# A change to a kernel

A Trainium2 kernel in raw Bass. Each change is traced through the code before it is run; then its result is given, and at the end why.

## The inputs

From the reference program:

~~~python
D_MODEL = 1024
BATCH = 1
SEQ = 256
DEPTH = 2
N_MIXERS = 3
HEAD_DIM = 64
DIFF_HEADS = D_MODEL // (2 * HEAD_DIM)
ATTN_QBLOCK = 128
DIL_HEADS = D_MODEL // HEAD_DIM
DIL_PATTERNS = ((128, 1), (512, 4), (2048, 16))
DIL_QBLOCK = 64
RWKV_HEADS = D_MODEL // HEAD_DIM
DECAY_LORA = 64
AAA_LORA = 64
GATE_LORA = 128
MEM_LEN = 256
XATT_HEADS = 4
D_FF = 2816
CONV_WIDTH = 3
ALPHA = (2 * DEPTH) ** 0.25
BETA = (8 * DEPTH) ** -0.25
LN_EPS = 1e-5
GN_EPS = 64e-5
NEG_INF = -1e30
N_A = len(range(0, DEPTH, N_MIXERS))
N_B = len(range(1, DEPTH, N_MIXERS))
N_C = len(range(2, DEPTH, N_MIXERS))
GRID_W = 64
CTX_LEN = 256
N_MIXERS_2 = 2
EPS = 1e-6
SSD_EXPAND = 2
D_INNER = SSD_EXPAND * D_MODEL
SSD_HEADDIM = 64
SSD_HEADS = D_INNER // SSD_HEADDIM
SSD_GROUPS = 8
SSD_HPG = SSD_HEADS // SSD_GROUPS
SSD_STATE = 128
SSD_CONV_K = 5
SSD_CHUNK = 64
SSD_GN = SSD_GROUPS * SSD_STATE
SSD_CONV_DIM = D_INNER + 2 * SSD_GN
SSD_PROJ_DIM = D_INNER + SSD_CONV_DIM + 2 * SSD_HEADS
def setup_inputs(seed=0):
    out = dict(first_inputs(seed))
    for name, value in second_inputs(seed + 1).items():
        if name != "x":
            out[name + "_2"] = value
    return out
def setup_inputs(seed=0):
    import zlib
    import numpy as np
    out = dict(_drawn_inputs(seed))
    spreads = {}
    factors = {'diff_lambda': 5.956, 'ssd_d_skip_2': 8.0}
    for name, (base, spread) in spreads.items():
        noise = np.random.default_rng([zlib.crc32(name.encode()), seed]).standard_normal(out[name].shape)
        drawn = base * np.exp(spread * noise) if base else spread * noise
        out[name] = jnp.asarray(drawn.astype(out[name].dtype))
    for name, factor in factors.items():
        out[name] = (out[name] * factor).astype(out[name].dtype)
    return out
~~~

## The kernel

This version passes the check below. Parts that the changes do not touch are left out, as marked.

~~~python
import math
from contextlib import ExitStack, contextmanager
import concourse.bass as bass
import numpy as np
from concourse import mybir
F32 = mybir.dt.float32
F32R = mybir.dt.float32r
I32 = mybir.dt.int32
ALU = mybir.AluOpType
ACT = mybir.ActivationFunctionType
AX = mybir.AxisListType
P = 128
D = 1024
T = 256
NT = T // P
KC = D // P
SLAB = 2048
RING = 4
# ... lines 19 to 33 left out
SH = 32
SG = 8
# ... lines 36 to 95 left out
NPT = _at
# ... lines 97 to 103 left out
MORE_SEMS = ["in_ctx", "in_wdt", "mod_ready", "n_ready", "abs_ready", "e_ready", "dA_ready",
             "cum_ready", "ean_ready", "cact_ready", "conv_done", "xw_ready", "dec_ready",
             "m_ready", "m_used", "v_ready", "row_used", "out_ready", "qscale_ready",
# ... lines 107 to 118 left out
        step = self.per.get(key, 0)
# ... lines 120 to 137 left out
    def took(self, name, k=1):
        return self.up(("took", name), k)
# ... lines 140 to 145 left out
def build(nc, slabs, x_in, xT_in, memT_in, ctx_in, pt_in, row_in, ln_in, wdt_in, out):
    with ExitStack() as ctx:
        def sb(name, shape, dt=F32):
            return ctx.enter_context(nc.sbuf_tensor(name, shape, dt))
# ... lines 150 to 153 left out
        S = {name: ctx.enter_context(nc.semaphore(name)) for name in SEMS}
        landed = [ctx.enter_context(nc.semaphore(f"slab_landed{s}")) for s in range(RING)]
        aside_landed = [ctx.enter_context(nc.semaphore(f"aside_landed{s}")) for s in range(2)]
        full = {r: [ctx.enter_context(nc.semaphore(f"full_{r}{b}")) for b in range(8)]
                for r in ("act", "dve")}
        free = {r: [ctx.enter_context(nc.semaphore(f"free_{r}{b}")) for b in range(8)]
                for r in ("act", "dve")}
# ... lines 161 to 186 stand in the diff
            n = int(np.prod(dims))
            assert at + n <= 28672, (at, dims)
# ... lines 189 to 238 left out
        goT = tri[:, :, :, :].rearrange("p a b c -> p (a b c)").rearrange("p (a b) -> p a b", a=8)
# ... lines 240 to 244 left out
        head_kept = tri[:, 3, 1, :]
        def sc_at(k, place):
            return sc_in[:, 32 * k + 30 - 2 * place:32 * k + 62 - 2 * place]
# ... lines 248 to 253 left out
        def part(name, at, *dims):
            return nc.alloc_sbuf_tensor_at(name, [P, *dims], F32R, offset=at)
        w_lo = part("w_lo", ring_at, RING, SLAB)
        w_hi = part("w_hi", arena_at + 4 * 20496, RING, SLAB)
        x_hi = part("x_hi", arena_at + 4 * 18432, KC, T)
        x_lo = part("x_lo", tri_at, KC, T)
        m_hi = part("m_hi", arena_at + 4 * 6144, KC, T)
        m_lo = part("m_lo", arena_at + 4 * 8192, KC, T)
        h_hi = part("h_hi", arena_at, FC, T)
        h_lo = part("h_lo", arena_at + 4 * FC * T, FC, T)
# ... lines 264 to 266 left out
        block = ctx.enter_context(nc.Block())
# ... lines 268 to 271 left out
        bT = cut(10240, SG, T)
        cT = cut(12288, SG, T)
        h0T = cut(14336, SG, 512)
# ... lines 275 to 277 left out
        xn2 = cut(23040, NT, D)
        cpre = cut(23040, 4, 512)
        cact = cut(25088, 4, 512)
# ... lines 281 to 284 left out
        wdt2 = part("wdt2", dist_at, KC, P)
        s_hi = part("s_hi", arena_at + 4 * 14336, 2, KC, T)
        s_lo = part("s_lo", xt2_at, KC, 2 * T)
        w_half = [part(f"w_half{at}", arena_at + 4 * at, KC, P)
# ... lines 289 to 295 stand in the diff
            s = (FIRST["sxb"] + c // 2) % RING
            return t[:, s, :].rearrange("p (k c) -> p k c", k=KC)[:, :, (c % 2) * P:(c % 2 + 1) * P]
        seg = cut(22528, 2, 768)
        mT = [cut(24064, 768), cut(24832, 768), lnrow[:, 1, 0:768],
              tri[:, 2:4, :, :].rearrange("p a b c -> p (a b c)")[:, 0:768]]
        cea = [xT[:, 2 * i:2 * i + 2, :] for i in range(4)]
        ea = [dist[:, i, :].rearrange("p (d t) -> p d t", d=2) for i in range(2)]
# ... lines 303 to 308 left out
        acT = part("acT", arena_at + 4 * 28032, T)
# ... lines 310 to 312 left out
        pair_sum = part("pair_sum", arena_at + 4 * 28480, 64)
# ... lines 314 to 326 left out
        def mod_col(layer, part, c, s):
            return mod[:, layer, part, c, s:s + 1]
        modA_v = modA.rearrange("p (c s) -> p c s", s=2)
        def modulation(v, L, layer):
            v.wait_ge(full["dve"][4], L.filled(4))
            rows_of = lambda l: mod[:, l, :, :, :].rearrange("p a c s -> p (a c) s")
            bias = lambda l: pt[:, PT[f"ada_b{l}"]].unsqueeze(2).to_broadcast([P, 48, 2])
            if layer:
                v.tensor_tensor(rows_of(0)[:, 44:48, :],
                                bank[4][:, 96:104].rearrange("p (a s) -> p a s", s=2),
                                bias(0)[:, 44:48, :], ALU.add).then_inc(S["mod_late"], 1)
                v.wait_ge(S["mod_late"], L.own("mod_late"))
                ins = mod_rows(v, 4, 128, LATE_ADA[0], len(LATE_ADA))
            else:
                ins = v.tensor_tensor(rows_of(0)[:, 0:44, :],
                                      bank[4][:, 0:88].rearrange("p (a s) -> p a s", s=2),
                                      bias(0)[:, 0:44, :], ALU.add)
            ins.then_inc(free["dve"][4], 1)
            v.wait_ge(free["dve"][4], L.freed(4))
        def mod_rows(v, b, at, first, n):
            dst = mod[:, 1, :, :, :].rearrange("p a c s -> p (a c) s")[:, 2 * first:2 * (first + n), :]
            bias = pt[:, PT["ada_b1"]][:, 2 * first:2 * (first + n)]
            return v.tensor_tensor(
                dst.rearrange("p (u c) s -> p u c s", c=2),
                bank[b][:, at:at + 64].rearrange("p (c u s) -> p u c s", c=2, u=16)[:, 0:n, :, :],
                bias.rearrange("p (u c) -> p u c", c=2).unsqueeze(3).to_broadcast([P, n, 2, 2]),
                ALU.add)
# ... lines 354 to 357 left out
        def more_pool(pool, L, rstd, ln_rows, lo, los):
            def lo_half(c):
                pool.wait_ge(S["hi_ready"], L.took("hi_ready"))
                pool.tensor_tensor(half_slab(w_lo, c), half_slab(ring, c), half_of(c)[:, :, :].bitcast(F32),
                                   ALU.subtract).then_inc(S["lo_ready"], 1)
            def lo_swo(j):
                s = (FIRST["swo"] + j) % RING
                for h in range(2):
                    c = slice(h * SLAB // 2, (h + 1) * SLAB // 2)
                    pool.wait_ge(S["hi_ready"], L.took("hi_ready"))
                    pool.tensor_tensor(w_lo[:, s, c], ring[:, s, c], w_swo[j % 4][:, c].bitcast(F32),
                                       ALU.subtract).then_inc(S["lo_ready"], 1)
            def bias_load(k):
                pool.dma_start(lnrow[:, 1:2, :], ln_in[:, k:k + 1, :].to_broadcast([P, 1, D])
# ... lines 372 to 378 left out
            pool.memset(tri[:, :, :, :], 1.0).then_inc(S["g_step"], 1)
            pool.wait_ge(S["g_step"], L.own("g_step"))
            for m, (op, sign) in enumerate([(ALU.is_ge, 1), (ALU.is_ge, -1),
                                            (ALU.is_gt, 1), (ALU.is_gt, -1)]):
                pool.affine_select(out=tri[:, m, :, :], in_=tri[:, m, :, :], compare_op=op,
# ... lines 384 to 390 left out
            def add_squares(g):
                pool.wait_ge(S["yy_ready"], g + 1)
                pool.tensor_tensor(ssq.rearrange("p (c t) -> p c t", c=2),
                                   ssq.rearrange("p (c t) -> p c t", c=2), ring_z[g % 2], ALU.add) \
                    .then_inc(S["ssq_ready"], 1)
                pool.wait_ge(S["ssq_ready"], L.own("ssq_ready"))
# ... lines 397 to 412 stand in the diff
            rstd()
            pool.wait_ge(S["x_split"], marks["split0"])
# ... lines 415 to 441 left out
        def more_vector(v, L, step, network, split_x, by_chunks, norm_stats, norm_scale):
            def row_var(tt):
                v.wait_ge(S["sq_ready"], L.took("sq_ready", 2))
                v.tensor_reduce(st_var, sq_eps[:, tt:tt + 1, :].to_broadcast([P, 2, 3]), AX.X,
                                ALU.add).then_inc(S["var_ready"], 1)
# ... lines 447 to 469 left out
            def gains(layer, part, name):
                g = pt[:, PT[name]].unsqueeze(2).to_broadcast([P, KC, 2])
                v.scalar_tensor_tensor(out=modA_v, in0=mod[:, layer, part, :, :], scalar=1.0,
                                       in1=g, op0=ALU.add, op1=ALU.mult).then_inc(S["mod_ready"], 1)
# ... lines 474 to 524 left out
            def rms_var(acc2, width):
                v.tensor_scalar(var2, acc2, 1.0 / width, EPS, ALU.mult, ALU.add) \
# ... lines 527 to 553 left out
            rms_var(sq[:, 1, 0:1].to_broadcast([P, NT]), D)
            norm_scale(1)
            v.wait_ge(S["rstd_ready"], L.took("rstd_ready"))
            rms_scale(xn2, x, 0)
            v.wait_ge(S["sq_ready"], L.took("sq_ready"))
            rms_var(sq[:, 1, 1:2].to_broadcast([P, NT]), D)
            v.wait_ge(S["rstd_ready"], L.took("rstd_ready"))
            rms_scale(xn2, x, 1)
# ... lines 562 to 570 left out
                half_of_rows = slice(h * 64, (h + 1) * 64)
                step(v.tensor_copy(dcol[half_of_rows, :], skip[half_of_rows, h, :]))
# ... lines 573 to 580 stand in the diff
                                ALU.add).then_inc(free["dve"][7], 1)
                v.wait_ge(free["dve"][7], L.freed(7))
                step(v.tensor_scalar(m, u, 0.0, None, ALU.max))
# ... lines 584 to 598 stand in the diff
                                            op1=ALU.add))
                v.scalar_tensor_tensor(out=dA, in0=dtn, scalar=-1.0,
                                       in1=expA.unsqueeze(1).to_broadcast([P, 4, 64]),
                                       op0=ALU.mult, op1=ALU.mult).then_inc(S["dA_ready"], 1)
                v.wait_ge(S["dA_ready"], L.own("dA_ready"))
# ... lines 604 to 619 left out
            def taps(dst, src, n, j):
# ... lines 621 to 623 left out
                for k in (0, 1, 3, 4):
                    o = k - 2
                    lo, hi = max(0, -o), T - max(0, o)
                    ins = v.scalar_tensor_tensor(out=d3[:, :, lo:hi], in0=s3[:, :, lo + o:hi + o],
                                                 scalar=pt[:, scw + k * 32 + j:scw + k * 32 + j + 1],
                                                 in1=d3[:, :, lo:hi], op0=ALU.mult, op1=ALU.add)
                    if k < 4:
# ... lines 631 to 639 stand in the diff
                taps(cpre[:, b, :], bank[b][:, :], 2, j).then_inc(free["dve"][b], 1)
                v.wait_ge(free["dve"][b], L.freed(b))
            for b in range(4, 8):
                v.wait_ge(free["act"][b], marks["xs"][b])
            def states(g):
                if g >= 4:
                    v.wait_ge(free["act"][4 + g % 4], marks["states"][4 + g % 4] + g // 4)
                for d in range(2):
                    wv = wend[:, :, 32 * d + 4 * g:32 * d + 4 * g + 4].unsqueeze(3) \
                        .to_broadcast([P, NT, 4, 64])
                    ins = v.tensor_tensor(
                        xw[g % 4][:, 2 * d:2 * d + 2, :].rearrange("p t (h e) -> p t h e", h=4),
                        heads4(xs_ctx[:, :, g * 256:(g + 1) * 256]), wv, ALU.mult)
                    if d == 0:
                        step(ins)
                    else:
                        ins.then_inc(S["xw_ready"], 1)
# ... lines 657 to 665 stand in the diff
                    ins = taps(cpre[:, j, part], bank[j][:, part], 1, 24 + 2 * j + c)
                    if c == 0:
# ... lines 668 to 675 stand in the diff
                v.wait_ge(full["dve"][6], L.filled(6))
                for d in range(2):
                    w = dtn[:, 2:4, 32 * d + 4 * g:32 * d + 4 * g + 4].unsqueeze(3) \
                        .to_broadcast([P, NT, 4, 64])
# ... lines 680 to 686 left out
            def masked_scores(g):
                v.wait_ge(S["g_off"], L.took("g_off"))
                for d in range(2):
                    ins = v.tensor_tensor(
                        gT[:, g % 2, 384 * d:384 * (d + 1)].rearrange("p (a b) -> p a b", a=3)[:, 0:3:2, :],
                        bank[2][:, :].rearrange("p (a b) -> p a b", a=4)[:, 0:4:3, :],
                        tri[:, d, 0, 0:P].unsqueeze(1).to_broadcast([P, 2, P]), ALU.mult)
# ... lines 694 to 697 left out
            def bounded(q):
# ... lines 699 to 701 left out
                v.tensor_tensor(seg[:, b, :].rearrange("p (d a c) -> p d a c", d=2, a=3)[:, :, 0:3:2, :],
                                bank[b][:, :].rearrange("p (d a c) -> p d a c", d=2, a=2),
                                own_sum.to_broadcast([P, 2, NT, P]), ALU.min) \
                    .then_inc(S["min_ready"], 1)
                v.wait_ge(S["min_ready"], L.own("min_ready"))
            def head(q):
# ... lines 708 to 711 left out
                step(v.tensor_tensor(cea[q % 4], ea[q % 2],
                                     cT[:, g, :].unsqueeze(1).to_broadcast([P, 2, T]), ALU.mult))
                v.wait_ge(free["act"][q % 2], marks["heads_act"][q % 2] + q // 2 + 1)
                v.tensor_tensor(mT[q % 4], seg[:, q % 2, :], gT[:, g % 2, :], ALU.mult) \
                    .then_inc(S["m_ready"], 1)
                v.wait_ge(S["m_ready"], L.own("m_ready"))
            def combine(g):
                b, y = 4 + g % 2, ring_y[g % 2]
                v.wait_ge(full["dve"][b], L.filled(b))
                for c in range(2):
                    ins = v.scalar_tensor_tensor(out=y[:, c, :], in0=xsT[:, 2 * g + c, :],
                                                 scalar=dcol[:, 2 * g + c:2 * g + c + 1],
                                                 in1=bank[b][:, c * T:(c + 1) * T],
                                                 op0=ALU.mult, op1=ALU.add)
# ... lines 726 to 732 left out
            def split_y(g):
                v.wait_ge(S["y_hi"], L.took("y_hi"))
                snw = PT["snw"].start + 2 * g
                for c in range(2):
                    ins = v.scalar_tensor_tensor(
                        out=yT_lo[:, 2 * g + c, :], in0=ring_y[g % 2][:, c, :],
                        scalar=pt[:, snw + c:snw + c + 1], in1=yT_hi[:, 2 * g + c, :].bitcast(F32),
# ... lines 740 to 814 left out
            v.tensor_scalar(var2, conv_var, 0.0, EPS, ALU.max, ALU.add).then_inc(S["var_ready"], 1)
# ... lines 816 to 872 left out
        def more_scalar(a, L, copy_out, proj_T, proj_N, x_to_T, network, hi):
# ... lines 874 to 887 left out
            def modulated(dst, layer, part, s):
                mod_out(dst, lambda k: modA_v[:, k, s:s + 1],
                        lambda k: mod_col(layer, part, k, s))
            def hi_half(c):
                g = FIRST["sxb"] + c // 2
                a.wait_ge(landed[g % RING], 16 * (g // RING + 1))
                a.activation(half_of(c)[:, :, :], half_slab(ring, c), ACT.Copy) \
                    .then_inc(S["hi_ready"], 1)
            def hi_swo(j):
                g = FIRST["swo"] + j
                a.wait_ge(landed[g % RING], 16 * (g // RING + 1))
                for h in range(2):
                    c = slice(h * SLAB // 2, (h + 1) * SLAB // 2)
                    a.activation(w_swo[j % 4][:, c], ring[:, g % RING, c], ACT.Copy) \
                        .then_inc(S["hi_ready"], 1)
            def first_tap(dst, src, j):
                scw, scb = PT["scw"].start + 64 + j, PT["scb"].start + j
                return a.activation(dst, src, ACT.Identity, scale=pt[:, scw:scw + 1],
                                    bias=pt[:, scb:scb + 1])
# ... lines 907 to 917 left out
            for j in range(24 + 2):
# ... lines 919 to 924 left out
                if j == 3:
                    a.wait_ge(S["abs_ready"], L.took("abs_ready"))
                    a.activation(tmp[5], tmp[4], ACT.Exp, scale=-1.0).then_inc(S["e_ready"], 1)
                if j >= 2:
# ... lines 929 to 932 left out
                                 bank[b][:, 0:256].rearrange("p (n c) -> p n c", n=2))
# ... lines 934 to 940 stand in the diff
                    a.wait_ge(free["dve"][j % 4], marks["conv"][j % 4] + j // 4 + 1)
                    a.activation(cact[:, j % 4, 0:T], cpre[:, j % 4, 0:T], ACT.Silu) \
# ... lines 943 to 949 stand in the diff
                    first_tap(cpre[:, j, part], bank[j][:, part], 24 + 2 * j + c) \
# ... lines 951 to 954 left out
                a.wait_ge(free["dve"][j], marks["conv"][j] + 7)
# ... lines 956 to 963 stand in the diff
                snw = PT["snw"].start + 2 * g
                for c in range(2):
                    a.activation(yT_hi[:, 2 * g + c, :], ring_y[g % 2][:, c, :], ACT.Copy,
                                 scale=pt[:, snw + c:snw + c + 1]) \
# ... lines 968 to 980 left out
            def decays(q):
                b = q % 2
                a.wait_ge(S["min_ready"], L.took("min_ready"))
                if q >= 2:
                    a.wait_ge(S["m_ready"], q - 1)
# ... lines 986 to 998 left out
            for q in range(SH + 4):
# ... lines 1000 to 1002 left out
                if q < SH:
                    decays(q)
                if j == 3 and g + 1 < SG:
# ... lines 1006 to 1018 stand in the diff
            for j in range(4, 8):
                hi_swo(j)
# ... lines 1021 to 1027 left out
            def tile_out(layer, part, tt, q):
                b = 4 + 2 * tt + q
                a.wait_ge(full["act"][b], L.filled(b))
                for c in range(4):
                    k = 4 * q + c
                    ins = a.activation(xT[:, k, tt * P:(tt + 1) * P], bank[b][:, c * P:(c + 1) * P],
                                       ACT.Identity, scale=modA_v[:, k, 1:2],
                                       bias=mod_col(layer, part, k, 1))
# ... lines 1036 to 1055 left out
            def diagonals(j, first=0, end=CONF_K):
                for k in range(first, end):
                    w = pt[:, PT["dww"].start + k * KC + j:PT["dww"].start + k * KC + j + 1]
                    ins = a.activation(diag[j][:, k, :], ident[:, :], ACT.Copy, scale=w)
# ... lines 1060 to 1063 left out
            for j in range(KC):
# ... lines 1065 to 1067 left out
                a.activation(uraw[:, j, 0:T], bank[j % 4][:, 0:T], ACT.Identity,
                             bias=pt[:, pb1 + j:pb1 + j + 1]).then_inc(S["a_step"], 1)
                a.activation(uraw[:, j, T:2 * T], bank[j % 4][:, T:2 * T], ACT.Sigmoid,
                             bias=pt[:, pb1 + 8 + j:pb1 + 9 + j]).then_inc(free["act"][j % 4], 1)
# ... lines 1072 to 1074 left out
            for k in conv_order:
                if k < PE_CONV:
                    b = PT["dwb"].start + k
                    copy_out(k, vT[:, k, :], bank[k][:, 0:T], bias=pt[:, b:b + 1])
# ... lines 1079 to 1083 left out
            for k in range(KC):
# ... lines 1085 to 1088 left out
                a.activation(wT[:, k, :], vT[:, k, :], ACT.Silu, scale=pt[:, clg + k:clg + k + 1],
                             bias=pt[:, clb + k:clb + k + 1]).then_inc(S["w_ready"], 1)
# ... lines 1091 to 1096 left out
        def more_tensor(pe, L, free_of, frees, fill, slab, begun, col_T, col_T_split, col_N, rows,
                        rows_split, tokens_to_T, project, for_rounds, mark, split_pairs, ada_into,
                        columns_of):
            def gate(layer, part, b):
                pe.wait_ge(free_of(b), frees(b))
                for c in range(4):
                    ins = pe.matmul(bank[b][:, c * P:(c + 1) * P],
                                    mod_col(layer, part, 4 * b + c, 1).to_broadcast([P, P]),
                                    ident[:, :], start=True, stop=True)
                fill(ins, b, "act")
            def rms_to_T(src, stage, *row_of):
                marks.setdefault("res", []).append(mark("dve"))
                for tt in range(NT):
                    gate(*row_of, tt)
                    for q in range(2):
# ... lines 1112 to 1114 left out
                        for k in range(4):
                            c = 4 * q + k
                            ins = pe.transpose(bank[b][:, k * P:(k + 1) * P],
                                               src[:, tt, c * P:(c + 1) * P], ident[:, :])
                        fill(ins, b, "act")
                marks.setdefault("gate", []).append(mark("act"))
                marks["x" + stage] = mark("act")
# ... lines 1122 to 1125 left out
            def network(stage):
                for_rounds("act")
                marks[stage] = mark("act")
# ... lines 1129 to 1134 left out
            def half(c, dst, hi_, lo_, new, waits=None):
                if new:
                    pe.wait_ge(S["lo_ready"], L.took("lo_ready"))
                wh, wl = half_of(c), half_slab(w_lo, c)
                for k in range(KC):
                    if waits and k % 2 == 0:
                        pe.wait_ge(S[waits], L.took(waits))
                    ins = pe.matmul(dst, wh[:, k, :], hi_(k), start=(k == 0), stop=False)
                    begun(ins, k == 0 and c % 2 == 0 and waits != "c_split" and (c >= 4 or not new))
                    pe.matmul(dst, wh[:, k, :], lo_(k), start=False, stop=False)
                    ins = pe.matmul(dst, wl[:, k, :], hi_(k), start=False, stop=(k == KC - 1))
                return ins
            ctx = (lambda k: s_hi[:, 0, k, :], lambda k: s_lo[:, k, 0:T])
# ... lines 1148 to 1157 left out
            def turn(src, tt):
                if tt == 0:
                    for b_ in (4, 5, 6, 7):
                        pe.wait_ge(free_of(b_), frees(b_))
                pe.wait_ge(S["n_ready"], L.took("n_ready"))
                for q in range(4):
                    for c in range(2):
                        k = 2 * q + c
                        ins = pe.transpose(bank[4 + q][:, c * T + tt * P:c * T + (tt + 1) * P],
                                           src[:, tt, k * P:(k + 1) * P], ident[:, :])
                    if tt:
                        fill(ins, 4 + q, "act")
# ... lines 1170 to 1193 stand in the diff
                    pe.wait_ge(free_of(j % 4), frees(j % 4))
                    if j < 4:
                        ins = half(j, bank[j][:, T:2 * T], *lat, False, "x_split" if j == 0 else None)
                    else:
                        ins = half(j, bank[j % 4][:, :].rearrange("p (s t) -> p s t", s=2), *both, True)
                    fill(ins, j % 4, "act", "dve")
                if j == 2:
                    pe.wait_ge(S["dt_ready"], L.took("dt_ready"))
                    pe.wait_ge(free_of(7), frees(7))
                    for t in range(4):
# ... lines 1204 to 1210 stand in the diff
                        pe.wait_ge(free_of(b_), frees(b_))
                    for n, (stream, masks) in enumerate([(2, (0, 1)), (0, (3, 2))]):
                        for tt in range(NT):
                            for d, mk in enumerate(masks):
                                at = n * 128 + tt * 64 + 32 * d
                                for st in range(NT):
                                    ins = pe.matmul(bank[5][:, at:at + 32],
                                                    tri[:, mk, st, tt * P:(tt + 1) * P],
# ... lines 1219 to 1221 left out
                    for r in range(4):
                        d = r % 2
                        for st in range(NT):
                            ins = pe.matmul(bank[6][32 * r:32 * r + 32, 0:T],
# ... lines 1226 to 1248 stand in the diff
                for d in range(2):
                    for st in range(NT):
                        ins = pe.matmul(bank[b][:, d * 256:(d + 1) * 256],
                                        bN[:, st, g * P:(g + 1) * P],
# ... lines 1253 to 1260 stand in the diff
                b = q % 2
                pe.wait_ge(free_of(b), frees(b))
                for d in range(2):
                    r = 32 * d + q
                    ins = pe.matmul(bank[b][:, d * T:(d + 1) * T],
                                    pair_sum[:, r:r + 1].to_broadcast([P, P]), acT[:, :],
                                    start=True, stop=True)
                fill(ins, b, "dve", "act")
            def gate_part(g, part):
                w = ring[:, FIRST[f"sz{g}"] % RING, :].rearrange("p (k c) -> p k c", k=KC)
# ... lines 1271 to 1278 left out
                if part == 1:
                    fill(ins, 3, "act")
# ... lines 1281 to 1286 stand in the diff
                        fill(ins, 7, "act")
            def tokens_of(g):
                pe.wait_ge(free_of(6), frees(6))
                for tt in range(NT):
                    for c in range(2):
                        ins = pe.transpose(bank[6][:, tt * T + c * P:tt * T + (c + 1) * P],
                                           xsT[:, 2 * g + c, tt * P:(tt + 1) * P], ident[:, :])
# ... lines 1294 to 1301 left out
            def two_heads(r):
                g, c = r // 2, r % 2
                b = 4 + g % 2
                if c == 0:
                    pe.wait_ge(free_of(b), frees(b))
                pe.wait_ge(S["m_ready"], L.took("m_ready", 2))
                for n, (d, st, lo, hi_, at) in enumerate([(0, None, 0, T, 0), (1, None, 0, T, 0),
                                                          (0, 0, 0, T, 0), (1, 1, 0, T, 512),
                                                          (0, 1, P, T, 256), (1, 0, 0, P, 384)]):
                    for p in range(2):
                        h = 2 * c + p
                        e = h * 64 + (d if st is None else st) * 256
                        ins = pe.matmul(bank[b][p * 64:(p + 1) * 64, c * T + lo:c * T + hi_],
                                        h0T[:, g, e:e + 64] if st is None else
                                        xdt[:, g % 2, d, e:e + 64],
                                        cea[h][:, d, :] if st is None else
                                        mT[h][:, at:at + hi_ - lo],
                                        start=(n == 0), stop=(n == 5))
                    if n == 1 and r == SH // 2 - 1:
                        ins.then_inc(S["h0_used"], 1)
                if c == 0:
                    ins.then_inc(S["m_used"], 1)
                else:
                    fill(ins, b, "dve")
            tokens_of(0)
            scores_of(0)
            for q in range(SH):
# ... lines 1329 to 1334 left out
                if j == 1 and g + 1 < SG:
                    tokens_of(g + 1)
                if j == 2 and g + 1 < SG:
# ... lines 1338 to 1345 stand in the diff
                wl = w_lo[:, s, :].rearrange("p (k c) -> p k c", k=2)
                t = slice(tt * P, (tt + 1) * P)
                for k in ks:
                    sh, sl = yT_hi[:, 2 * j + k, t], yT_lo[:, 2 * j + k, t]
                    first, end = j == 0 and k == 0, j == 7 and k == 1
                    for n, (st, w) in enumerate([(sh, wh), (sh, wl), (sl, wh)]):
                        for h in hs:
                            ins = pe.matmul(bank[2 * tt + h][:, :], st,
                                            w[:, k, h * 512:(h + 1) * 512],
                                            start=(first and n == 0), stop=(end and n == 2))
                            begun(ins, begins and k == ks[0] and n == 0 and h == hs[0])
# ... lines 1357 to 1364 stand in the diff
                if j == 5:
                    pe.wait_ge(free_of(6), frees(6))
                    pe.wait_ge(S["ssq_ready"], SG)
# ... lines 1368 to 1370 left out
                                            ssq[:, c * T + tt * P:c * T + (tt + 1) * P],
                                            half16[:, 0:1], start=(c == 0), stop=(c == 1))
# ... lines 1373 to 1378 stand in the diff
            for j in (6, 7):
                pe.wait_ge(S["lo_ready"], L.took("lo_ready", 2))
                pe.wait_ge(S["y_split"], L.took("y_split"))
                swo_tile(j, 0, (0, 1), (0, 1), j == 6)
            swo_tile(6, 1, (0, 1), (0, 1), False)
            for h in range(2):
                swo_tile(7, 1, (0, 1), (h,), h == 0)
# ... lines 1386 to 1389 left out
            marks["pw1"] = mark("act")
# ... lines 1391 to 1420 left out
            for b, part in ((6, conv_mean), (7, rstd2)):
# ... lines 1422 to 1424 left out
                for tt in range(NT):
                    ins = pe.matmul(bank[b][:, tt * P:(tt + 1) * P],
                                    part[:, tt:tt + 1].to_broadcast([P, P]), ident[:, :],
                                    start=True, stop=True)
                fill(ins, b, "dve")
            marks["conv_rows"] = mark("dve")
# ... lines 1431 to 1434 left out
            marks["res"].append(mark("dve"))
        marks = {}
        @block.tensor
        def _(pe):
            L = Ledger(pe, S)
            last = {}
            def free_of(b):
                return free[last.get(b, "act")][b]
            def frees(b):
                return L.now((last.get(b, "act"), b))
            filled_dve = {b: 0 for b in range(8)}
            def fill(ins, b, first, then=None):
                ins.then_inc(full[first][b], 1)
                if first == "dve":
                    filled_dve[b] += 1 if L.per is None else 5
                last[b] = then or first
                L.up((last[b], b))
# ... lines 1452 to 1456 left out
            def slab(stage, u, i=0):
                g = FIRST[stage] + u
                pe.wait_ge(landed[g % RING], 16 * (g // RING + 1) + i * 16)
# ... lines 1460 to 1540 left out
            def rows_split(stage, src=(h_hi, h_lo), n_slabs=FC // 2, ready=("hT_ready", 2), hook=None):
                second_first = stage in ("fo0", "fo1")
                for b_ in (2, 3) if second_first else (0, 1, 2, 3):
                    pe.wait_ge(free_of(b_), frees(b_))
# ... lines 1545 to 1569 left out
                for j in range(n_slabs - 2):
                    ready_for(j)
                    if j == 0 and second_first:
                        tile(j, 1, (0, 1), (0, 1), True)
                        for b_ in (0, 1):
                            pe.wait_ge(free_of(b_), frees(b_))
# ... lines 1576 to 1586 left out
            def rows(stage, n, src, ready=None, hook=None):
                for b_ in (0, 1, 2, 3):
                    pe.wait_ge(free_of(b_), frees(b_))
# ... lines 1590 to 1655 left out
            def cross(layer):
                project_split("T", f"xq{layer}", turned_x())
                for b_ in (0, 1, 2, 3):
                    pe.wait_ge(free_of(b_), frees(b_))
# ... lines 1660 to 1760 left out
            def network(layer):
# ... lines 1762 to 1776 left out
                else:
                    for b_ in (5, 6):
                        pe.wait_ge(free_of(b_), frees(b_))
# ... lines 1780 to 1815 left out
            for b_ in (0, 1, 2, 3):
                pe.wait_ge(free_of(b_), frees(b_))
# ... lines 1818 to 1829 left out
            for h in range(2, DIFF_HEADS + 3):
                if h < DIFF_HEADS:
                    scores_of_head(h)
                if h >= 3:
                    g = h - 3
                    for b_ in (g % 2, 2):
                        pe.wait_ge(free_of(b_), frees(b_))
# ... lines 1837 to 1871 left out
            for b_ in (0, 1, 2, 3):
                pe.wait_ge(free_of(b_), frees(b_))
# ... lines 1874 to 1932 left out
            for b_ in (6, 7):
                pe.wait_ge(free_of(b_), frees(b_))
# ... lines 1935 to 1950 left out
        def _(pool):
# ... lines 1952 to 1963 left out
            pool.memset(ident[:, :], 0.0).then_inc(S["g_step"], 1)
# ... lines 1965 to 2077 left out
        def _(sp):
# ... lines 2079 to 2082 left out
            for g in range(STREAM):
# ... lines 2084 to 2087 left out
                sp.dma_start(ring[:, g % RING, :], slabs[SOURCE[g]]).then_inc(landed[g % RING], 16)
                if g == 1:
                    sp.dma_start(sideT, memT_in).then_inc(S["in_mem"], 16)
                if g == 2:
                    sp.dma_start(row[:, :], row_in.to_broadcast([P, NROW])).then_inc(S["in_row"], 16)
                if g == 3:
                    sp.dma_start(x[:, :, :], x_in).then_inc(S["in_x"], 16)
                    sp.dma_start(pt[:, :], pt_in).then_inc(S["in_pt"], 16)
# ... lines 2096 to 2102 left out
        def _(v):
            L = Ledger(v, S)
            def step(ins):
                ins.then_inc(S["v_step"], 1)
                v.wait_ge(S["v_step"], L.own("v_step"))
            def norm_stats(tt, rows):
                in_bank = rows < 5
                for h in range(2):
# ... lines 2111 to 2117 left out
                    else:
                        v.scalar_tensor_tensor(out=part, in0=part, scalar=ALPHA, in1=bank[b][:, :],
                                               op0=ALU.mult, op1=ALU.add).then_inc(free["dve"][b], 1)
# ... lines 2121 to 2125 left out
                v.tensor_reduce(st_var, st_mv[:, tt, 1:3].unsqueeze(1).to_broadcast([P, 2, 2]),
                                AX.X, ALU.add).then_inc(S["var_ready"], 1)
# ... lines 2128 to 2327 left out
            v.tensor_reduce(lam2[:, 0:2], lp, AX.X, ALU.add).then_inc(S["lam_ready"], 1)
# ... lines 2329 to 2333 left out
            v.tensor_reduce(pick, ident.rearrange("p (q c) -> p c q", q=4), AX.X,
                            ALU.add).then_inc(S["pick_ready"], 1)
# ... lines 2336 to 2340 left out
            for h in range(DIFF_HEADS + 6):
# ... lines 2342 to 2380 left out
                if 0 <= h - 4 < DIFF_HEADS:
# ... lines 2382 to 2389 left out
                    v.tensor_scalar(ss16[:, 2 * g:2 * g + 2], ss16[:, 2 * g:2 * g + 2], LN_EPS, None,
                                    ALU.add).then_inc(S["var_o"], 1)
# ... lines 2392 to 2465 left out
        def _(a):
# ... lines 2467 to 2524 left out
            def hi(stage, u, i=0):
                g = FIRST[stage] + u
                a.wait_ge(landed[g % RING], 16 * (g // RING + 1) + i * 16)
# ... lines 2528 to 2732 left out
def kernel(**inputs):
# ... lines 2734 to 2771 left out
    pt = {"ada_b0": col(a["ada_b_2"][0]), "ada_b1": col(a["ada_b_2"][1]),
# ... lines 2773 to 2803 left out
~~~

## The check

Each version is built for the chip and then run in the instruction-level simulator with its race detector on. The run must end, and the outputs must be finite and agree with the reference within bounds. A version can fail by a data race, a semaphore race, a deadlock, NaN or inf, wrong values, a read of memory that it has not written, or a refusal by the build. The simulator fills memory that was never written with NaN and refuses most reads of bytes that still belong to an earlier tile.

## Change 1, to the kernel above

~~~diff
--- before.py
+++ after.py
@@ -161,26 +161,26 @@
         bank = [ctx.enter_context(nc.psum_tensor(f"bank{b}", [P, 512], F32)) for b in range(8)]
         def aligned():
             return -(-nc.sbuf_base // 32) * 32
-        tri_at = aligned()
-        tri = sb("tri", [P, 4, NT, T])
-        xt2_at = aligned()
-        xt2 = sb("xt2", [P, KC, 2 * T])
+        ring_at = aligned()
+        ring = sb("ring", [P, RING, SLAB])
         x = sb("x", [P, NT, D])
         ident = sb("ident", [P, P])
         dist0 = sb("dist0", [P, 2 * T])
+        dist_at = aligned()
+        dist = sb("dist", [P, NT, 2 * T])
         lnrow = sb("lnrow", [P, 2, D])
         row = sb("row", [P, NROW])
         mod = sb("mod", [P, 2, 6, 8, 2])
         sc_in = sb("sc_in", [P, KC * 32 + 30])
         xlat = sb("xlat", [P, KC, T])
+        pt = sb("pt", [P, NPT])
+        tri_at = aligned()
+        tri = sb("tri", [P, 4, NT, T])
+        xt2_at = aligned()
+        xt2 = sb("xt2", [P, KC, 2 * T])
         arena_at = aligned()
         arena = sb("arena", [P, 28688])
-        ring_at = aligned()
-        ring = sb("ring", [P, RING, SLAB])
-        dist_at = aligned()
-        dist = sb("dist", [P, NT, 2 * T])
         small = sb("small", [P, 528])
-        pt = sb("pt", [P, NPT])
         xT = xt2[:, :, T:2 * T]
         sideT = xt2[:, :, 0:T]
         def cut(at, *dims):
@@ -289,7 +289,7 @@
                   for at in (12288, 13312, 18432, 19456, 20480, 21504)]
         yT_hi = part("yT_hi", arena_at, 16, T)
         yT_lo = part("yT_lo", arena_at + 4 * 18432, 16, T)
-        w_swo = [part(f"w_swo{at}", arena_at + 4 * at, SLAB) for at in (10240, 12288, 14336, 16384)]
+        w_swo = [part(f"w_swo{at}", arena_at + 4 * at, SLAB) for at in (10240, 20480, 14336, 16384)]
         def half_of(c):
             return w_half[(0, 1, 2, 3)[c % 4] if c < 24 else (4, 5, 2, 3)[c % 4]]
         def half_slab(t, c):
@@ -397,16 +397,16 @@
             for g in range(6):
                 add_squares(g)
             lo_swo(0)
+            lo_swo(1)
             add_squares(6)
-            for j in range(1, 4):
+            lo_swo(2)
+            lo_swo(3)
+            add_squares(7)
+            for j in range(4, 7):
                 lo_swo(j)
-            add_squares(7)
-            lo_swo(4)
-            lo_swo(5)
             rstd(second=True)
             pool.wait_ge(S["x_ready"], L.took("x_ready", 2 * NT))
             bias_load(12)
-            lo_swo(6)
             lo_swo(7)
             lo("h0", 0)
             rstd()
@@ -573,8 +573,23 @@
             v.tensor_tensor(pair_sum[:, :], ident[:, 0:64], ident[:, 64:128], ALU.add) \
                 .then_inc(S["dt_ready"], 1)
             v.wait_ge(S["dt_ready"], L.own("dt_ready"))
-            def steps_of_time():
+            def steps_of_time(part):
                 u, m, z, z2, s, e = tmp
+                if part == 0:
+                    softplus_arguments(u, m, s)
+                elif part == 1:
+                    v.wait_ge(S["e_ready"], L.took("e_ready"))
+                    step(v.tensor_scalar(z2, e, 2.0, None, ALU.add))
+                    step(v.reciprocal(z2, z2))
+                    step(v.tensor_tensor(z, e, z2, ALU.mult))
+                elif part == 2:
+                    step(v.tensor_tensor(z2, z, z, ALU.mult))
+                    step(v.tensor_scalar(s, z2, 1.0 / 17, None, ALU.mult))
+                    series(s, z2, (15, 13, 11, 9))
+                else:
+                    series(s, z2, (7, 5, 3))
+                    rates(m, z, s)
+            def softplus_arguments(u, m, s):
                 v.wait_ge(full["dve"][7], L.filled(7))
                 v.tensor_tensor(u, bank[7][:, 0:256].rearrange("p (t h) -> p t h", t=4),
                                 row[:, ROW["dt_bias"]].unsqueeze(1).to_broadcast([P, 4, 64]),
@@ -584,15 +599,11 @@
                 step(v.tensor_scalar(s, u, -1.0, None, ALU.mult))
                 v.tensor_tensor(s, s, u, ALU.max).then_inc(S["abs_ready"], 1)
                 v.wait_ge(S["abs_ready"], L.own("abs_ready"))
-                v.wait_ge(S["e_ready"], L.took("e_ready"))
-                step(v.tensor_scalar(z2, e, 2.0, None, ALU.add))
-                step(v.reciprocal(z2, z2))
-                step(v.tensor_tensor(z, e, z2, ALU.mult))
-                step(v.tensor_tensor(z2, z, z, ALU.mult))
-                step(v.tensor_scalar(s, z2, 1.0 / 17, None, ALU.mult))
-                for k in (15, 13, 11, 9, 7, 5, 3):
+            def series(s, z2, terms):
+                for k in terms:
                     step(v.scalar_tensor_tensor(out=s, in0=s, scalar=1.0 / k, in1=z2, op0=ALU.add,
                                                 op1=ALU.mult))
+            def rates(m, z, s):
                 step(v.scalar_tensor_tensor(out=s, in0=s, scalar=1.0, in1=z, op0=ALU.add,
                                             op1=ALU.mult))
                 step(v.scalar_tensor_tensor(out=dtn, in0=s, scalar=2.0, in1=m, op0=ALU.mult,
@@ -631,9 +642,9 @@
                         step(ins)
                 return ins
             for j in range(24):
-                if j == 3:
-                    steps_of_time()
-                if j == 7:
+                if 3 <= j < 7:
+                    steps_of_time(j - 3)
+                if j == 11:
                     sums_of_time()
                 b = j % 4
                 v.wait_ge(S["pre0_ready"], L.took("pre0_ready"))
@@ -657,9 +668,7 @@
                         v.wait_ge(S["xw_ready"], L.own("xw_ready"))
             def heads4(ap):
                 return ap.rearrange("p t (h e) -> p t h e", h=4)
-            for g in range(4):
-                states(g)
-            for j in range(4):
+            def read_out(j):
                 v.wait_ge(S["pre0_ready"], L.took("pre0_ready"))
                 for c in range(2):
                     part = slice(c * T, (c + 1) * T)
@@ -668,8 +677,16 @@
                         step(ins)
                 ins.then_inc(free["dve"][j], 1)
                 v.wait_ge(free["dve"][j], L.freed(j))
-            for g in range(4, SG):
+            for g in range(4):
                 states(g)
+            read_out(0)
+            read_out(1)
+            states(4)
+            states(5)
+            read_out(2)
+            states(6)
+            states(7)
+            read_out(3)
             gains(0, 4, "nf0")
             v.wait_ge(S["conv_done"], L.took("conv_done"))
             def inputs_of(g):
@@ -934,7 +951,7 @@
                     else:
                         copy_out(b, bN[:, :, (k - 16) * P:(k - 15) * P],
                                  bank[b][:, 0:256].rearrange("p (n c) -> p n c", n=2))
-                if j == 7:
+                if j == 11:
                     a.wait_ge(S["cum_ready"], L.took("cum_ready"))
                     a.activation(eN, cumN, ACT.Exp).then_inc(S["ean_ready"], 1)
                 if j < 24:
@@ -943,7 +960,7 @@
                         .then_inc(S["cact_ready"], 1)
                     a.activation(xsT[:, j, :] if j < 16 else bT[:, j - 16, :],
                                  cpre[:, j % 4, T:2 * T], ACT.Silu).then_inc(S["a_step"], 1)
-            for j in range(4):
+            def read_out(j):
                 a.wait_ge(full["act"][j], L.filled(j))
                 for c in range(2):
                     part = slice(c * T, (c + 1) * T)
@@ -956,8 +973,18 @@
                 a.activation(cT[:, 2 * j:2 * j + 2, :], cpre[:, j, :].rearrange(
                     "p (c t) -> p c t", c=2), ACT.Silu).then_inc(
                         S["conv_done" if j == 3 else "a_step"], 1)
-            for g in range(SG):
+            def state(g):
                 copy_out(4 + g % 4, h0T[:, g, :])
+            read_out(0)
+            read_out(1)
+            state(0)
+            state(1)
+            read_out(2)
+            state(2)
+            state(3)
+            read_out(3)
+            for g in range(4, SG):
+                state(g)
             def turned(g):
                 a.wait_ge(S["yz_ready"], L.took("yz_ready"))
                 a.activation(ring_z[g % 2], ring_y[g % 2], ACT.Square).then_inc(S["yy_ready"], 1)
@@ -1006,13 +1033,12 @@
                     across_scores(g + 1)
                 if q == SH - 2:
                     copy_out(7, head_kept, bank[7][:, 0:T])
+                    hi_swo(1)
                 if j == 3 and g >= 1:
                     turned(g - 1)
                 if q == SH - 4:
                     hi_swo(0)
                 if q == SH:
-                    a.wait_ge(S["m_ready"], SH)
-                    hi_swo(1)
                     a.wait_ge(S["h0_used"], 1)
                     hi_swo(2)
                     hi_swo(3)
@@ -1170,24 +1196,32 @@
             pe.wait_ge(S["wdt_ready"], L.took("wdt_ready"))
             pe.wait_ge(S["c_split"], L.took("c_split", 4))
             time_steps(4, ctx)
-            for c in range(4):
-                pe.wait_ge(free_of(c), frees(c))
-                half(c, bank[c][:, 0:T], *ctx, True)
-                if c == 1:
-                    turn(xn2, 0)
             for j in range(4):
-                for c in (2 * j, 2 * j + 1):
-                    ins = pe.matmul(bank[j][:, T + (c % 2) * P:T + (c % 2 + 1) * P],
-                                    mod_col(0, 2, c, 1).to_broadcast([P, P]), ident[:, :],
-                                    start=True, stop=True)
-                fill(ins, j, "act")
+                pe.wait_ge(free_of(j), frees(j))
+                half(j, bank[j][:, 0:T], *ctx, True)
+                if j % 2:
+                    for b_ in (j - 1, j):
+                        for c in (2 * b_, 2 * b_ + 1):
+                            ins = pe.matmul(bank[b_][:, T + (c % 2) * P:T + (c % 2 + 1) * P],
+                                            mod_col(0, 2, c, 1).to_broadcast([P, P]), ident[:, :],
+                                            start=True, stop=True)
+                        fill(ins, b_, "act")
             marks.setdefault("gate", []).append(mark("act"))
-            turn(xn2, 1)
+            for tt in range(NT):
+                turn(xn2, tt)
             marks["latT"] = mark("act")
             for b_ in (0, 1, 2, 3):
                 pe.wait_ge(free_of(b_), frees(b_))
             marks["conv"] = mark("dve")
-            for j in range(24 + 2):
+            def chunk_to_rows(k):
+                b = 4 + k % 4
+                pe.wait_ge(S["cact_ready"], L.took("cact_ready"))
+                pe.wait_ge(free_of(b), frees(b))
+                for n in range(2):
+                    ins = pe.transpose(bank[b][:, n * P:(n + 1) * P],
+                                       cact[:, k % 4, n * P:(n + 1) * P], ident[:, :])
+                fill(ins, b, "act")
+            for j in range(24 + 1):
                 if j == 1:
                     time_steps(7, lat)
                 if j < 24:
@@ -1204,7 +1238,7 @@
                         ins = pe.matmul(bank[7][:, t * 64:(t + 1) * 64], dtT[:, t * P:(t + 1) * P],
                                         pair_sum[:, :].bitcast(F32), start=True, stop=True)
                     fill(ins, 7, "dve")
-                if j == 6:
+                if j == 10:
                     pe.wait_ge(S["dA_ready"], L.took("dA_ready"))
                     pe.wait_ge(S["consts"], L.took("consts", 4))
                     for b_ in (5, 6):
@@ -1226,23 +1260,17 @@
                                             dA[:, 2 + st, 32 * d:32 * d + 32], tri[:, d, st, :],
                                             start=(st == 0), stop=(st == NT - 1))
                     fill(ins, 6, "dve")
-                if j >= 2:
-                    k = j - 2
-                    b = 4 + k % 4
-                    pe.wait_ge(S["cact_ready"], L.took("cact_ready"))
-                    pe.wait_ge(free_of(b), frees(b))
-                    for n in range(2):
-                        ins = pe.transpose(bank[b][:, n * P:(n + 1) * P],
-                                           cact[:, k % 4, n * P:(n + 1) * P], ident[:, :])
-                    fill(ins, b, "act")
-            marks["xs"] = mark("act")
-            for j in range(4):
+                if 2 <= j < 25:
+                    chunk_to_rows(j - 2)
+            def read_out(j):
                 pe.wait_ge(free_of(j), frees(j))
                 for c in range(2):
                     ins = half(24 + 2 * j + c, bank[j][:, c * T:(c + 1) * T], *lat, True)
+                    if j == 0 and c == 0:
+                        chunk_to_rows(23)
+                        marks["xs"] = mark("act")
                 fill(ins, j, "act", "dve")
-            marks["states"] = mark("act")
-            for g in range(SG):
+            def state(g):
                 b = 4 + g % 4
                 pe.wait_ge(S["xw_ready"], L.took("xw_ready"))
                 pe.wait_ge(free_of(b), frees(b))
@@ -1253,8 +1281,17 @@
                                         xw[g % 4][:, 2 * d + st, :],
                                         start=(st == 0), stop=(st == NT - 1))
                 fill(ins, b, "act")
-            for b_ in (0, 1, 2, 3, 4, 5, 6, 7):
-                pe.wait_ge(free_of(b_), frees(b_))
+            read_out(0)
+            read_out(1)
+            marks["states"] = mark("act")
+            state(0)
+            state(1)
+            read_out(2)
+            state(2)
+            state(3)
+            read_out(3)
+            for g in range(4, SG):
+                state(g)
             pe.wait_ge(S["conv_done"], L.took("conv_done"))
             marks["heads_act"] = mark("act")
             def sums(q):
@@ -1281,6 +1318,8 @@
             def modulation_part(g, u):
                 if u < HEAD_ADA[g]:
                     place = sum(HEAD_ADA[:g]) + u
+                    if place == 0:
+                        pe.wait_ge(free_of(7), frees(7))
                     ins = ada_into(7, slab(f"sa{g}", u).rearrange("p (k c) -> p k c", k=KC),
                                    place, place == 0, place == 11)
                     if place == 11:
@@ -1338,8 +1377,6 @@
                     scores_of(g + 1)
                 if q % 2 and q >= 3:
                     two_heads((q - 3) // 2)
-            for b_ in (0, 1, 2, 3):
-                pe.wait_ge(free_of(b_), frees(b_))
             def swo_tile(j, tt, ks, hs, begins):
                 s = (FIRST["swo"] + j) % RING
                 wh = w_swo[j % 4][:, :].rearrange("p (k c) -> p k c", k=2)
@@ -1357,8 +1394,6 @@
                             if end and n == 2:
                                 fill(ins, 2 * tt + h, "dve")
             for j in range(6):
-                if j == 1:
-                    two_heads(SH // 2 - 1)
                 if j == 2:
                     pe.wait_ge(free_of(7), frees(7))
                     fill(columns_of(head_kept, 7, 0), 7, "dve")
@@ -1373,6 +1408,13 @@
                     fill(ins, 6, "dve")
                 pe.wait_ge(S["lo_ready"], L.took("lo_ready", 2))
                 pe.wait_ge(S["y_split"], L.took("y_split"))
+                if j == 0:
+                    for tt, h in ((0, 0), (1, 0), (0, 1), (1, 1)):
+                        if (tt, h) == (1, 1):
+                            two_heads(SH // 2 - 1)
+                        pe.wait_ge(free_of(2 * tt + h), frees(2 * tt + h))
+                        swo_tile(0, tt, (0, 1), (h,), tt == 0 and h == 0)
+                    continue
                 for k in range(2):
                     for tt in range(NT):
                         swo_tile(j, tt, (k,), (0, 1), k == 0 and tt == 0)
~~~

### Trace

1. Hunks in order.
- H1: SBUF allocation order changes; same tensors; `ring_at`, `dist_at`, `tri_at`, `xt2_at`, `arena_at` move.
- H2: `w_swo[1]` moves from arena word 12288 to 20480, 2048 words long.
- H3: GpSimd order of `lo_swo`, `add_squares`; `hi_ready`, `lo_ready`, `yy_ready`.
- H4, H5: `steps_of_time` split in four parts; `e_ready`, `dA_ready`.
- H6: vector parts at j = 3..6, `sums_of_time` at j = 11.
- H7: vector `states`/`read_out` interleaved.
- H8: scalar `cum_ready` wait at j = 11.
- H9, H10: scalar `read_out`/`state` interleaved; banks 0-7.
- H11: `hi_swo(1)` moves to `q == SH - 2`; `a.wait_ge(S["m_ready"], SH)` removed.
- H12: PE gate matmuls, `turn`, `chunk_to_rows`.
- H13: PE `dA_ready` block at j = 10; banks 5, 6.
- H14, H15: PE `read_out`/`state` interleave, `marks["xs"]`, `marks["states"]`; eight free waits removed.
- H16: bank 7 free wait added.
- H17 to H19: free waits of banks 0-3 and `two_heads(15)` move into j = 0.

2. H1. Each `*_at` is still taken directly before its tensor, and sizes are unchanged. Only alignment padding can differ, tens of bytes at most; `NROW` and `NPT` are left out, so no total can be formed. The aliases follow their tensors.

3. H2, H11, what the removed wait guarded. Old `w_swo[1]` covered words 12288..14336, which is `cT = cut(12288, SG, T)`. Vector `head(q)` reads `cT[:, g, :]` and then raises `m_ready`; `m_ready >= 32` put `hi_swo(1)` after the last read of `cT`. The new range is 20480..22528, so that reason is gone.

4. Who else occupies 20480..22528? `yT_lo = part("yT_lo", arena_at + 4 * 18432, 16, T)` spans 16 × 256 = 4096 words, 18432..22528. Chunk k lies at 18432 + 256k, so chunks 8..15 are exactly 20480..22528. `split_y(g)` writes `out=yT_lo[:, 2 * g + c, :]`, so g = 4..7 write there, and `swo_tile` reads `yT_lo[:, 2 * j + k, t]` for j = 4..7. `hi_swo(1)` writes `w_swo[1][:, c]` and `hi_swo(5)` writes `w_swo[5 % 4]`, the same bytes.

5. Order of those accesses. Scalar loop: `turned(g - 1)` runs at `j == 3 and g >= 1`, taking q = 4g + j as in the heads loop; `turned(4)` at q = 23, `turned(5)` at q = 27, `hi_swo(1)` at q = 30, `turned(6)` at q = 31, `turned(7)` at q = 35. `split_y(g)` waits `y_hi`; its increment in `turned` is left out, but it reads the `yT_hi` chunks that `turned` writes. So `split_y(4)` becomes ready near q = 23 and writes 20480..20992. Does `hi_swo(1)` wait for it? Its only wait is `landed[g % RING]`. An indirect order exists only if `split_y(4)` precedes on the vector engine a `bounded` or `head` whose `min_ready` or `m_ready` the scalar engine takes in `decays(30)` (`m_ready >= 29`). The vector loop that places `split_y` is left out.

6. The later writes. `split_y(6)` depends on `turned(6)`, after `hi_swo(1)`, and writes chunks 12, 13 (21504..22016), inside the second half of `w_swo[1]`. Those bytes are read by GpSimd `lo_swo(1)` (`w_swo[j % 4][:, c]`) and by PE `swo_tile(1, ...)` as `wh`. `split_y` waits only `y_hi` in the printed lines; nothing printed orders it against those reads. PE takes `swo_tile(1)` after `lo_ready` and `y_split` count 2 and after `two_heads(15)` (`m_ready` 32), which may or may not follow `split_y(6)` on the vector engine. `split_y(7)` is different: `turned(7)` needs `yz_ready` for g = 7, which follows `combine(7)`, which follows `two_heads(15)`. PE then issues `swo_tile(0, 1, ...)` and `swo_tile(1)`, reading all of `w_swo[1]` with `k` = 0, 1, including 22016..22528. The vector write of chunks 14, 15 has no wait on those matmuls: `two_heads(15)` fills the bank before them, and `split_y(7)` hangs only on that chain. Two unordered accesses to the same bytes follow.

7. Content, whatever the timing. `hi_swo(5)` writes `w_swo[1]` again, and `swo_tile(5)` needs at once `wh` = words 20480..22528 as weights and `sl` = `yT_lo` chunks 10, 11 (20992..21504) as activations. Both cannot hold. `swo_tile(4)` also reads chunks 8, 9 after a `hi_swo(1)` overwrite if `split_y(4)` came earlier. Weight high halves would be overwritten or taken as low parts of y, so values are wrong. Both aliases are float32r parts written before being read, so nothing unwritten appears, though reads come under a name other than the last writer's.

8. H3. `lo_swo(1)` needs `hi_swo(1)` at q = 30, `add_squares(6)` needs `turned(6)` at q = 31, `lo_swo(2)`, `lo_swo(3)` need q = 32, `add_squares(7)` q = 35. The order matches the scalar stream. `lo_swo(6)` now precedes `rstd(second=True)`; it needs `hi_swo(6)`, and PE raises the squares sum at j == 5 before needing `lo_ready` for 6. The waits inside `hi_swo(4..7)`'s neighbourhood are partly left out; no printed cycle.

9. H4 to H8, H13. Every instruction of `steps_of_time` is kept in order, each with `step` or with an increment and wait of its own. `abs_ready` at vector j = 3, `e_ready` from scalar j == 3, taken at vector j = 4; `dA_ready` at j = 6, taken by PE at j = 10; `cum_ready` at j = 11 on both engines. Bank 5: PE j = 10 fills it before `chunk_to_rows(8)` on bank 4; next bank 5 use, k = 9 at j = 11, waits `free_of(5)`, released by vector j = 11, and that release needs nothing from PE beyond j = 10. Previously j = 6 had the same residue modulo 4.

10. H12. The gate matmuls with `start=True` into columns T.. of banks j-1, j come after `half` has stopped there; the Trainium skill, PSUM — Partial Sum Buffer, says that flag clears written-bits and not data, so columns 0:T survive.

11. H7, H9, H10, H14, H15. PE `read_out(0)` issues `chunk_to_rows(23)`, needing `cact_ready` from scalar j = 23; scalar j = 25 copies it before its `read_out(0)`. PE `state(0)` needs `xw_ready` 1, from vector `states(0)`, which waits only `marks["xs"]`. Vector `states(4)` needs scalar `state(0)`, which follows scalar `read_out(1)`, needing vector `read_out(1)`, already done. `states(6)` needs scalar `state(2)`, after `read_out(2)`, done by the vector before. No cycle. `marks["states"]` for banks 4-7 equals the counts after chunk 23.

12. Removed free waits. `sums`, `tokens_of`, `two_heads` wait per bank, H16 covers bank 7, H19 covers banks 0-3 for `swo_tile`. Waits in `gate_part` and `scores_of` are left out.

13. Weighing. The certain fault is the overlap of `w_swo[1]` with `yT_lo` chunks 8..15. It gives wrong values on every schedule, but the unordered pair of step 6, `split_y(7)` or `split_y(6)` against the reads of `w_swo[1]`, comes before any output and should be reported by the race detector. A refused read under the other alias name is a lesser possibility. The forecast is a data race.

Verdict before the run: it fails with a data race (chance of passing: 6 in 100).

### Result

The version failed with a data race.

~~~text
RaceCondition: Single-core race (core 0)
WRITE(yT_lo_68) without proper synchronization with prior op READ(w_swo20480_70) which is Pool instruction #410, but this WRITE is only synchronized with Pool instructions through #405.
Prior Instruction I-11209 :  PL TensorTensor wait:S[hi_ready]>=336 out=[dt.float32r@w_lo_49_set+7168:[[8192, 128], [1, 1024]]] in=[dt.float32@ring_set+7168:[[8192, 128], [1, 1024]], dt.float32@w_swo20480_70_set+1024:[[2048, 128], [1, 1024]]] op=AluOpType.subtract  update:S[lo_ready]++1
Current Instruction I-14676 : DVE TensorScalarPtr wait:S[y_hi]>=7 out=[dt.float32r@yT_lo_68_set+3072:[[4096, 128], [1, 256]]] in=[dt.float32@xt2_set:[[4096, 128], [1, 256]], dt.float32@pt_set+508:[[816, 128], [1, 1]], dt.float32@yT_hi_67_set+3072:[[4096, 128], [1, 256]]] op0=AluOpType.mult reverse0=False op1=AluOpType.subtract reverse1=False apply_transpose=False is_tensor_scalar_addr=False is_scalar_tensor_tensor=True is_tensor_tensor_scan=False negate_second_output=False  update:S[v_step]++1
~~~

## Trying a fix

Step 6 found it. Pool #410 reads `w_swo20480` +1024, the second half in `lo_swo(1)`; `split_y(6)` (`y_hi`>=7) writes `yT_lo` +3072, chunk 12. Step 7 shows ordering cannot suffice: `w_swo[1]` needs words free at q = 30, which `h0T` groups 0..3 supply.

~~~diff
--- before.py
+++ after.py
@@ -290,5 +290,5 @@
         yT_hi = part("yT_hi", arena_at, 16, T)
         yT_lo = part("yT_lo", arena_at + 4 * 18432, 16, T)
-        w_swo = [part(f"w_swo{at}", arena_at + 4 * at, SLAB) for at in (10240, 20480, 14336, 16384)]
+        w_swo = [part(f"w_swo{at}", arena_at + 4 * at, SLAB) for at in (10240, 14336, 12288, 16384)]
         def half_of(c):
             return w_half[(0, 1, 2, 3)[c % 4] if c < 24 else (4, 5, 2, 3)[c % 4]]
~~~

Words 14336..16384 hold `h0T` groups 0..3, last read by `two_heads(7)`; `turned(5)` at q = 27 follows later PE work, so `hi_swo(1)` at q = 30 is ordered. `hi_swo(2)` takes `cT` after `h0_used`, which follows `m_ready` 32. `yT_lo` stays whole. The risk is that slab 6 now occupies 12288..14336 until its last tile, where a left-out writer may reach earlier, or that the first race hid another. Passing is likely. Chance of passing: 84 in 100.

The patched version passed the check.

The pass confirms that the layout clears the reported race. The patch cures the fault, since no `w_swo` slab overlaps `yT_lo`, and was not run on a chip. It adds no wait, keeps `hi_swo(1)` at q = 30 without the `m_ready` wait, and gives up only the offset 20480. That `turned(5)` follows PE reads of `h0T` rests partly on left-out lines, as does what else uses 12288..14336. No hunk was tested alone.

## Why change 1 failed

A write over bytes that another engine reads earlier needs proper synchronization with that read, as the message puts it; here the write is synchronized with Pool instructions only through #405, and the read is #410. Before the change, `w_swo[1]` lay on `cT` at 12288, clear of `yT_lo`, and `a.wait_ge(S["m_ready"], SH)` put its write after the last read of `cT`. The change put `w_swo[1]` on chunks 8..15 of `yT_lo`, and in the printed lines `split_y(6)` waits only for `y_hi`, not for the read in `lo_swo(1)`. A chip would be harmed too: by the code, `swo_tile(5)` needs the same words as weights and as `yT_lo` chunks 10, 11 at once (not run).

The trace in hindsight. Step 4 decided it with the overlap of `w_swo[1]` and `yT_lo` chunks 8..15. Step 6 named the reported pair, `split_y(6)` against `lo_swo(1)`, though it argued more firmly for `split_y(7)` against the PE reads, which the message does not name. Steps 5 and 6 rested on left-out lines for q = 4g + j, the `y_hi` increment and the placement of `split_y`; `y_hi>=7` fits one count for each `split_y` and says nothing of the other two. The content clash of step 7 goes with the offset and is absent from the patched version. Its pass bears out, for the simulator, that the hunks of steps 2 and 8 to 12 hold together, and no refusal over an alias name came first.

To carry over. When a change moves a hand-placed SBUF alias to a new offset, work out its word range and compare it with every other alias that is live in the same phase, then check each overlapping write against the other engines' reads and writes, and check whether both contents are needed at once, which no wait can mend.
